# Token-axis Fourier stage: half-spectrum matmuls on the Tensor engine, with even/odd recombination on the Vector engine

A Trainium2 kernel in raw Bass, reviewed for correctness before it was run.

## The reference

~~~python
import jax, jax.numpy as jnp
from jax import lax
import numpy as np
D_MODEL = 1024
BATCH = 1
SEQ = 256
DEPTH = 2
GRID_W = 64
CTX_LEN = 256
N_HEADS = 16
QK_NOPE = 64
QK_ROPE = 32
ROPE_FREQS = QK_ROPE // 4
V_HEAD = 64
Q_LORA = 256
KV_LORA = 128
ROPE_THETA = 10000.0
ATTN_DIM = N_HEADS * V_HEAD
SM_SCALE = (QK_NOPE + QK_ROPE) ** -0.5
Q_BLOCK = 128
F_GROUPS = 4
F_GROUP_DIM = 128
FOURIER_DIM = F_GROUPS * F_GROUP_DIM
OFF_KV = Q_LORA
OFF_KR = OFF_KV + KV_LORA
OFF_F = OFF_KR + QK_ROPE
OFF_G = OFF_F + FOURIER_DIM
IN_COLS = OFF_G + 2 * D_MODEL
D_FF = 2816
N_EXPERTS = 8
TOP_K = 2
D_FF_EXPERT = 3584
N_DENSE = (DEPTH + 1) // 2
N_MOE = DEPTH // 2
ALPHA = (2 * DEPTH) ** 0.25
BETA = (8 * DEPTH) ** -0.25
LN_EPS = 1e-6
RMS_EPS = 1e-6
kernel_name = "hybrid_mla_fnet_moe_diffusion_block"
def _layer_norm_f32(x):
    xf = x.astype(jnp.float32)
    mu = jnp.mean(xf, axis=-1, keepdims=True)
    var = jnp.mean(jnp.square(xf - mu), axis=-1, keepdims=True)
    return (xf - mu) * lax.rsqrt(var + LN_EPS)
def ln_affine(x, g, b):
    return (_layer_norm_f32(x) * g + b).astype(x.dtype)
def ln_modulate(x, shift, scale):
    return (_layer_norm_f32(x) * (1.0 + scale) + shift).astype(x.dtype)
def rms_norm(x, g):
    xf = x.astype(jnp.float32)
    y = xf * lax.rsqrt(jnp.mean(jnp.square(xf), axis=-1, keepdims=True) + RMS_EPS)
    return (y * g).astype(x.dtype)
def axial_rope_tables(n_tokens):
    n_rows = n_tokens // GRID_W
    rows = jnp.repeat(jnp.arange(n_rows), GRID_W)
    cols = jnp.tile(jnp.arange(GRID_W), n_rows)
    pos = jnp.stack([rows, cols], axis=-1).astype(jnp.float32)
    inv_freq = 1.0 / (ROPE_THETA ** (jnp.arange(ROPE_FREQS, dtype=jnp.float32) / ROPE_FREQS))
    ang = pos[..., None] * inv_freq
    return jnp.cos(ang), jnp.sin(ang)
def rope_2d(x, cos, sin):
    xs = x.reshape(x.shape[:-1] + (2, 2, ROPE_FREQS))
    x1, x2 = xs[..., 0, :], xs[..., 1, :]
    c, s = cos.astype(x.dtype), sin.astype(x.dtype)
    out = jnp.stack([x1 * c - x2 * s, x2 * c + x1 * s], axis=-2)
    return out.reshape(x.shape)
def mla_queries(proj, g_q, w_uq, rope):
    lead = proj.shape[:-1]
    q = (rms_norm(proj[..., :Q_LORA], g_q) @ w_uq).reshape(lead + (N_HEADS, QK_NOPE + QK_ROPE))
    qn, qr = q[..., :QK_NOPE], q[..., QK_NOPE:]
    if rope is not None:
        cos, sin = rope
        qr = rope_2d(qr, cos[:, None], sin[:, None])
    return qn, qr
def mla_keys(kv_proj, g_kv, w_uk, w_uv, rope):
    lead = kv_proj.shape[:-1]
    ckv = rms_norm(kv_proj[..., :KV_LORA], g_kv)
    kr = kv_proj[..., KV_LORA:]
    kn = (ckv @ w_uk).reshape(lead + (N_HEADS, QK_NOPE))
    v = (ckv @ w_uv).reshape(lead + (N_HEADS, V_HEAD))
    if rope is not None:
        cos, sin = rope
        kr = rope_2d(kr, cos, sin)
    return kn, kr, v
def attend(qn, qr, kn, kr, v):
    s = jnp.einsum('bqhd,bkhd->bhqk', qn, kn) + jnp.einsum('bqhr,bkr->bhqk', qr, kr)
    p = jax.nn.softmax(s.astype(jnp.float32) * SM_SCALE, axis=-1).astype(v.dtype)
    return jnp.einsum('bhqk,bkhd->bqhd', p, v)
def latent_attention(qn, qr, kn_all, kr_all, v_all):
    b, n = qn.shape[:2]
    nb = n // Q_BLOCK
    def to_blocks(t):
        return jnp.moveaxis(t.reshape((b, nb, Q_BLOCK) + t.shape[2:]), 1, 0)
    out = lax.map(lambda qs: attend(qs[0], qs[1], kn_all, kr_all, v_all), (to_blocks(qn), to_blocks(qr)))
    return jnp.moveaxis(out, 0, 1).reshape(b, n, ATTN_DIM)
def fourier_mix(u):
    b, n, _ = u.shape
    ug = u.reshape(b, n, F_GROUPS, F_GROUP_DIM).astype(jnp.float32)
    z = jnp.fft.fft2(ug, axes=(1, 3), norm="ortho")
    return jnp.real(z).astype(u.dtype).reshape(b, n, FOURIER_DIM)
def mixer_out(proj, attn, w_ao, w_fo, w_out):
    four = fourier_mix(proj[..., OFF_F:OFF_G])
    g_a = jax.nn.sigmoid(proj[..., OFF_G:OFF_G + D_MODEL])
    g_f = jax.nn.sigmoid(proj[..., OFF_G + D_MODEL:])
    merged = g_a * (attn @ w_ao) + g_f * (four @ w_fo)
    return merged @ w_out
def swiglu(h, wg, wu, wd):
    return (jax.nn.silu(h @ wg) * (h @ wu)) @ wd
def moe_ffn(h, w_router, b_router, wg, wu, wd):
    shape = h.shape
    t = h.reshape(-1, shape[-1])
    logits = (t @ w_router).astype(jnp.float32) + b_router.astype(jnp.float32)
    top_v, top_i = lax.top_k(logits, TOP_K)
    w = jax.nn.softmax(top_v, axis=-1)
    combine = jnp.sum(jax.nn.one_hot(top_i, N_EXPERTS, dtype=jnp.float32) * w[..., None], axis=1).astype(h.dtype)
    out = jnp.zeros_like(t)
    for e in range(N_EXPERTS):
        out = out + combine[:, e:e + 1] * swiglu(t, wg[e], wu[e], wd[e])
    return out.reshape(shape)
def setup_inputs(seed: int = 0) -> dict:
    key = jax.random.key(seed)
    ks = jax.random.split(key, 32)
    def nrm(k, shape, scale):
        return jax.random.normal(k, shape, jnp.float32) * scale
    D = D_MODEL
    return {
        "x": nrm(ks[0], (BATCH, SEQ, D), 1.0),
        "c": nrm(ks[1], (BATCH, D), 1.0),
        "ctx": nrm(ks[2], (BATCH, CTX_LEN, D), 1.0),
        "c_ctx": nrm(ks[3], (D,), 1.0),
        "w_mod": nrm(ks[4], (DEPTH, D, 6 * D), 0.5 * D ** -0.5),
        "b_mod": nrm(ks[5], (DEPTH, 6 * D), 0.02),
        "w_in": nrm(ks[6], (DEPTH, D, IN_COLS), D ** -0.5),
        "g_q": 1.0 + nrm(ks[7], (DEPTH, Q_LORA), 0.02),
        "w_uq": nrm(ks[8], (DEPTH, Q_LORA, N_HEADS * (QK_NOPE + QK_ROPE)), Q_LORA ** -0.5),
        "g_kv": 1.0 + nrm(ks[9], (DEPTH, KV_LORA), 0.02),
        "w_uk": nrm(ks[10], (DEPTH, KV_LORA, N_HEADS * QK_NOPE), KV_LORA ** -0.5),
        "w_uv": nrm(ks[11], (DEPTH, KV_LORA, N_HEADS * V_HEAD), BETA * KV_LORA ** -0.5),
        "w_ao": nrm(ks[12], (DEPTH, ATTN_DIM, D), ATTN_DIM ** -0.5),
        "w_fo": nrm(ks[13], (DEPTH, FOURIER_DIM, D), BETA * FOURIER_DIM ** -0.5),
        "w_out": nrm(ks[14], (DEPTH, D, D), BETA * D ** -0.5),
        "ln1_g": 1.0 + nrm(ks[15], (DEPTH, D), 0.02),
        "ln1_b": nrm(ks[16], (DEPTH, D), 0.02),
        "ln2_g": 1.0 + nrm(ks[17], (DEPTH, D), 0.02),
        "ln2_b": nrm(ks[18], (DEPTH, D), 0.02),
        "w_ff_gate": nrm(ks[19], (N_DENSE, D, D_FF), D ** -0.5),
        "w_ff_up": nrm(ks[20], (N_DENSE, D, D_FF), BETA * D ** -0.5),
        "w_ff_down": nrm(ks[21], (N_DENSE, D_FF, D), BETA * D_FF ** -0.5),
        "w_router": nrm(ks[22], (N_MOE, D, N_EXPERTS), D ** -0.5),
        "b_router": nrm(ks[23], (N_MOE, N_EXPERTS), 0.01),
        "w_e_gate": nrm(ks[24], (N_MOE, N_EXPERTS, D, D_FF_EXPERT), D ** -0.5),
        "w_e_up": nrm(ks[25], (N_MOE, N_EXPERTS, D, D_FF_EXPERT), BETA * D ** -0.5),
        "w_e_down": nrm(ks[26], (N_MOE, N_EXPERTS, D_FF_EXPERT, D), BETA * D_FF_EXPERT ** -0.5),
    }
def reference(x, c, ctx, c_ctx, w_mod, b_mod, w_in, g_q, w_uq, g_kv, w_uk, w_uv, w_ao, w_fo, w_out,
              ln1_g, ln1_b, ln2_g, ln2_b, w_ff_gate, w_ff_up, w_ff_down,
              w_router, b_router, w_e_gate, w_e_up, w_e_down):
    n_lat = x.shape[1]
    rope = axial_rope_tables(n_lat)
    def channel_mixer(h, l):
        i = l // 2
        if l % 2 == 0:
            return swiglu(h, w_ff_gate[i], w_ff_up[i], w_ff_down[i])
        return moe_ffn(h, w_router[i], b_router[i], w_e_gate[i], w_e_up[i], w_e_down[i])
    for l in range(DEPTH):
        last = l == DEPTH - 1
        mod_x = jnp.split(jax.nn.silu(c) @ w_mod[l] + b_mod[l], 6, axis=-1)
        mod_x = [m[:, None, :] for m in mod_x]
        mod_c = jnp.split(jax.nn.silu(c_ctx) @ w_mod[l] + b_mod[l], 6, axis=-1)
        sh1x, sc1x, gt1x, sh2x, sc2x, gt2x = mod_x
        sh1c, sc1c, gt1c, sh2c, sc2c, gt2c = mod_c
        h_x = ln_modulate(x, sh1x, sc1x)
        h_c = ln_modulate(ctx, sh1c, sc1c)
        proj_x = h_x @ w_in[l]
        qn_x, qr_x = mla_queries(proj_x, g_q[l], w_uq[l], rope)
        kn_x, kr_x, v_x = mla_keys(proj_x[..., OFF_KV:OFF_F], g_kv[l], w_uk[l], w_uv[l], rope)
        if last:
            kv_c = h_c @ w_in[l][:, OFF_KV:OFF_F]
        else:
            proj_c = h_c @ w_in[l]
            kv_c = proj_c[..., OFF_KV:OFF_F]
        kn_c, kr_c, v_c = mla_keys(kv_c, g_kv[l], w_uk[l], w_uv[l], None)
        attn_x = latent_attention(qn_x, qr_x,
                                  jnp.concatenate([kn_c, kn_x], axis=1),
                                  jnp.concatenate([kr_c, kr_x], axis=1),
                                  jnp.concatenate([v_c, v_x], axis=1))
        y_x = mixer_out(proj_x, attn_x, w_ao[l], w_fo[l], w_out[l])
        x = ln_affine(ALPHA * x + gt1x * y_x, ln1_g[l], ln1_b[l])
        if not last:
            qn_c, qr_c = mla_queries(proj_c, g_q[l], w_uq[l], None)
            attn_c = attend(qn_c, qr_c, kn_c, kr_c, v_c).reshape(ctx.shape[0], ctx.shape[1], ATTN_DIM)
            y_c = mixer_out(proj_c, attn_c, w_ao[l], w_fo[l], w_out[l])
            ctx = ln_affine(ALPHA * ctx + gt1c * y_c, ln1_g[l], ln1_b[l])
        f_x = channel_mixer(ln_modulate(x, sh2x, sc2x), l)
        x = ln_affine(ALPHA * x + gt2x * f_x, ln2_g[l], ln2_b[l])
        if not last:
            f_c = channel_mixer(ln_modulate(ctx, sh2c, sc2c), l)
            ctx = ln_affine(ALPHA * ctx + gt2c * f_c, ln2_g[l], ln2_b[l])
    return x
_drawn_inputs = setup_inputs
def setup_inputs(seed=0):
    import zlib
    import numpy as np
    out = dict(_drawn_inputs(seed))
    spreads = {}
    factors = {'ctx': 8.0,
     'c_ctx': 8.0,
     'b_mod': 8.0,
     'g_q': 8.0,
     'w_uq': 8.0,
     'g_kv': 8.0,
     'w_uk': 8.0,
     'w_uv': 6.343,
     'w_ao': 6.248,
     'b_router': 57.254}
    for name, (base, spread) in spreads.items():
        noise = np.random.default_rng([zlib.crc32(name.encode()), seed]).standard_normal(out[name].shape)
        drawn = base * np.exp(spread * noise) if base else spread * noise
        out[name] = __import__('jax').numpy.asarray(drawn.astype(out[name].dtype))
    for name, factor in factors.items():
        out[name] = (out[name] * factor).astype(out[name].dtype)
    return out
~~~

## The kernel before

This version passed the check below.

Parts that the change does not touch are left out, as marked.

~~~python
from contextlib import ExitStack
import numpy as np
import concourse.bass as bass
from concourse import mybir
ALU = mybir.AluOpType
ACT = mybir.ActivationFunctionType
AX = mybir.AxisListType
F32 = mybir.dt.float32
F32R = mybir.dt.float32r
I32 = mybir.dt.int32
U32 = mybir.dt.uint32
P = 128
D = 1024
KD = D // P
SEQ = 256
CTX = 256
NTOK = SEQ + CTX
TT = NTOK // P
DEPTH = 2
HEADS = 16
NOPE = 64
ROPE = 32
QK = NOPE + ROPE
VH = 64
Q_LORA = 256
KV_LORA = 128
FG = 4
FC = 128
OFF_KV = Q_LORA
OFF_KR = OFF_KV + KV_LORA
OFF_F = OFF_KR + ROPE
OFF_G = OFF_F + FG * FC
HEADS_SIZE = 8 * QK + 4 * NOPE + 4 * VH
D_FF = 2816
FT = D_FF // P
NE = 8
D_FE = 3584
SM_SCALE = float(QK) ** -0.5
ALPHA = float((2 * DEPTH) ** 0.25)
EPS = 1e-6
SLOTS = 4
SLOT = 2048
HIS = 3
SPLIT = ("heads", "ga", "gf", "ao", "fo", "out", "fg", "fu", "fd")
LO_DVE = SLOT * 3 // 4
NFC = D_FE // 512
JOB_CHUNKS = 6 * NFC
E_SLOTS = SLOTS + 2
assert JOB_CHUNKS % E_SLOTS == 0 and JOB_CHUNKS % HIS == 0
SECOND = P // 2
HEAVY = P + SECOND
MID = 2
FEW = {True: {"a": P // 4, "b": P // 4}, MID: {"a": P // 2, "b": P // 4}, False: {"b": P // 2}}
LIGHT = ("a", "b")
MID_SECOND = P // 4
ROWS = {True: (("second", 0, SECOND), ("a", SECOND, P // 4), ("b", SECOND + P // 4, P // 4)),
        MID: (("second", 0, MID_SECOND), ("b", MID_SECOND, P // 4), ("a", SECOND, P // 2)),
        False: (("second", 0, SECOND), ("b", SECOND, P // 2))}
ROW_OF = {two: {c: r0 for c, r0, _ in ROWS[two]} for two in ROWS}
KINDS = ("second", "a", "b")
FIRST_LIGHT = {two: min(ROW_OF[two][c] for c in FEW[two]) for two in ROWS}
NJOB = 2 * NE
NSLOT = 20
C_ID = 0
C_DFTC = C_ID + P
C_DFTT = C_DFTC + 2 * FC
C_COS = C_DFTT + 4 * SEQ
C_SIN = C_COS + NTOK
C_PERM = C_SIN + NTOK
C_SEL = C_PERM + P
C_ONE = C_SEL + 2
C_EPS = C_ONE + 1
C_END = C_EPS + 1
S_C = 0
S_GQ = S_C + 2 * KD
S_GKV = S_GQ + 2 * DEPTH
S_ROUTER = S_GKV + DEPTH
S_BMOD = S_ROUTER + KD * NE
S_END = S_BMOD + DEPTH * 6 * KD
R_IOTA = 0
R_TRI = R_IOTA + P
R_E = R_TRI + P
R_E8 = R_E + NSLOT
R_IOTAH = R_E8 + NJOB
R_IOTAQ = R_IOTAH + P
R_END = R_IOTAQ + P
# ... lines 87 to 94 left out
JOB_ORDER = job_chunks()
CHUNK_OF = {c: n for n, c in enumerate(JOB_ORDER)}
# ... lines 97 to 104 left out
BLOCKS = {True: block_order("aabababab" + "aabbb"), False: block_order("b" * NFC)}
# ... lines 106 to 164 left out
PLANS = {two: expert_plan(two) for two in (True, MID, False)}
CHUNKS = {two: body_chunks(PLANS[two])[0] for two in PLANS}
FREED = {two: body_chunks(PLANS[two])[1] for two in PLANS}
RING_AT = {two: {c: n for n, c in enumerate(CHUNKS[two])} for two in PLANS}
FREED_AT = {two: {c: n for n, c in enumerate(FREED[two])} for two in PLANS}
SHARED = {two: [s for s in PLANS[two] if s[0] in ("gather", "scatter", "turn_sel", "slot_w", "next", "turn") or
                s[0] == "turn2" and two] for two in PLANS}
AHEAD = 2
assert all(CHUNKS[two][n] == ("e", n) for two in PLANS for n in range(AHEAD))
BODY = {two: len(CHUNKS[two]) for two in PLANS}
RING = {True: 9, MID: 9, False: 7}
assert all(BODY[two] % RING[two] == 0 for two in PLANS) and BODY[False] == 2 * JOB_CHUNKS
TURNS = {two: 16 * BODY[two] // RING[two] for two in PLANS}
def ring_chunks(w):
# ... lines 179 to 187 left out
    for l in range(DEPTH):
        w_in = w["w_in"][l]
        in_cols = ((0, Q_LORA), (OFF_KV, KV_LORA + ROPE), (OFF_F, 2 * FC), (OFF_F + 2 * FC, 2 * FC))
        for ch in IN_ORDER[l]:
            rows(("in", l, ch), w_in, KD, *in_cols[ch])
# ... lines 193 to 229 left out
DOWN = [(0, FT % 4)] + [(f, 4) for f in range(FT % 4, FT, 4)]
assert FT % 4 == 2
DOWN_CHUNKS = [(0, 2, (0, 1))] + [(fg, 4, (dh,)) for fg, _ in DOWN[1:] for dh in range(2)]
DOWN_GROUP = [(g, i == 0 or c[0] != DOWN_CHUNKS[i - 1][0], i + 1 == len(DOWN_CHUNKS) or DOWN_CHUNKS[i + 1][0] != c[0])
              for h in range(2) for i, c in enumerate(DOWN_CHUNKS)
              for g in (h * len(DOWN) + [f for f, _ in DOWN].index(c[0]),)]
DOWN_DONE = [max(c for c, (k, _, _) in enumerate(DOWN_GROUP) if k == g) + 1 for g in range(2 * len(DOWN))]
OUT_HALVES = ((1, 0), (1,))
OUT_CHUNKS = (((0, 0), (0, 1), (1, 0), (1, 1)), ((0, 0), (1, 0), (0, 1), (1, 1)))
IN_ORDER = ((0, 1, 2, 3), (0, 2, 3, 1))
MERGE = [(kind, jj) for kind in ("ga", "gf", "ao", "fo") for jj in range(4)]
GATE_BLOCKS = (4, 5, 10, 11)
EARLY_MOD = (0, 2, 1, 3)
FOURIER_MOD = {1: 4, 4: 5}
MERGE_MOD = ({4: 8, 6: 9, 8: 10, 10: 11}, {})
DENSE_MOD = {(fp, 1): fp - 2 for fp in range(2, 10)}
ATT_MOD = ({48: 6, 51: 7}, {24: 8, 26: 9})
LAST_MOD = {10: (0, (2, 3)), 11: (1, (4, 5))}
HEADS_AT = ((2, 18), (2, 10))
HI_LEFT = ((12, 8, 4), (8, 6, 4))
LO_LEFT = ((9, 5, 1), (5, 3, 1))
# ... lines 251 to 283 left out
def build(nc, w, out):
    ctx = ExitStack()
    with ctx:
        def sem(name):
            return ctx.enter_context(nc.semaphore(name))
        const = ctx.enter_context(nc.sbuf_tensor("const", [P, C_END], F32))
        at_const = nc.sbuf_base - 4 * C_END
        small = ctx.enter_context(nc.sbuf_tensor("small", [P, S_END], F32))
        bmod = ctx.enter_context(nc.sbuf_tensor("bmod", [DEPTH * 12, 512], F32))
        x_res = ctx.enter_context(nc.sbuf_tensor("x_res", [P, TT, D], F32))
        at_x = nc.sbuf_base - 4 * TT * D
        w_hi = ctx.enter_context(nc.sbuf_tensor("w_hi", [P, HIS, SLOT], F32R))
        ring = ctx.enter_context(nc.sbuf_tensor("ring", [P, SLOTS, SLOT], F32))
        h_t = ctx.enter_context(nc.sbuf_tensor("h_t", [P, KD, NTOK], F32))
# ... lines 298 to 300 left out
        reg_q = ctx.enter_context(nc.sbuf_tensor("reg_q", [P, 12288], F32))
        at_q = nc.sbuf_base - 4 * 12288
        reg_v = ctx.enter_context(nc.sbuf_tensor("reg_v", [P, 2048], F32))
        at_v = nc.sbuf_base - 4 * 2048
        reg_a = ctx.enter_context(nc.sbuf_tensor("reg_a", [P, 4096], F32))
        at_a = nc.sbuf_base - 4 * 4096
        reg_f = ctx.enter_context(nc.sbuf_tensor("reg_f", [P, 2048], F32))
        at_f = nc.sbuf_base - 4 * 2048
        lat_kv = ctx.enter_context(nc.sbuf_tensor("lat_kv", [P, NTOK], F32))
        at_lat = nc.sbuf_base - 4 * NTOK
        lat_q = ctx.enter_context(nc.sbuf_tensor("lat_q", [P, 2, NTOK], F32))
        reg_p = ctx.enter_context(nc.sbuf_tensor("reg_p", [P, 3, 512], F32))
        at_p = nc.sbuf_base - 4 * 3 * 512
        reg_r = ctx.enter_context(nc.sbuf_tensor("reg_r", [P, 3, NTOK], F32))
        at_r = nc.sbuf_base - 4 * 3 * NTOK
        gate1 = ctx.enter_context(nc.sbuf_tensor("gate1", [P, 2, D], F32))
        gate2 = ctx.enter_context(nc.sbuf_tensor("gate2", [P, 2, D], F32))
        at_gate2 = nc.sbuf_base - 4 * 2 * D
        c_act = ctx.enter_context(nc.sbuf_tensor("c_act", [P, KD, 32], F32))
        modcol = ctx.enter_context(nc.sbuf_tensor("modcol", [P, DEPTH, 4, KD, 2], F32))
        stat = ctx.enter_context(nc.sbuf_tensor("stat", [P, 80], F32))
        bn = stat[:, 0:12].rearrange("p (a b) -> p a b", a=2)
        ln_mv = stat[:, 12:20].rearrange("p (n a) -> p n a", a=2)
        ln_std = stat[:, 20:24]
        ln_rstd = stat[:, 24:28]
        s_top, s_neg, s_sum, s_inv = (stat[:, 28 + 4 * i:32 + 4 * i] for i in range(4))
        c_sigm = stat[:, 48:48 + 2 * KD]
        mod_cols = stat[:, 64:72].rearrange("p (k s) -> p k s", s=2)
        p_last = ctx.enter_context(nc.sbuf_tensor("p_last", [P, 512], F32))
        mod_pm = ctx.enter_context(nc.sbuf_tensor("mod_pm", [P, 2, 512], F32))
        psum = ctx.enter_context(nc.psum_tensor("psum", [P, 8, 512], F32))
        ident = const[:, C_ID:C_ID + P]
        dft_c = const[:, C_DFTC:C_DFTC + 2 * FC]
        dft_t = const[:, C_DFTT:C_DFTT + 4 * SEQ].rearrange("p (t a n) -> p t a n", t=2, a=2)
        cos = const[:, C_COS:C_COS + NTOK]
        sin = const[:, C_SIN:C_SIN + NTOK]
        perm = const[:, C_PERM:C_PERM + P]
        sel = const[:, C_SEL:C_SEL + 2]
        one = const[:, C_ONE:C_ONE + 1]
        eps = const[:, C_EPS:C_EPS + 1]
        b_cols = small[:, S_BMOD:S_END].rearrange("p (l c k) -> p l c k", l=DEPTH, k=4)
        c_raw = small[:, S_C:S_C + 2 * KD].rearrange("p (k s) -> p k s", s=2)
        w_router = small[:, S_ROUTER:S_BMOD].rearrange("p (k e) -> p k e", e=NE)
        q_t = reg_q[:, 0:4096].rearrange("p (b h n) -> p b h n", b=2, h=4)
        k_t = reg_q[:, 4096:8192].rearrange("p (b h n) -> p b h n", b=2, h=4)
        p_t = reg_q[:, 8192:12288].rearrange("p (b h k n) -> p b h k n", b=2, h=2, k=4)
        u_t = reg_q[:, 0:2048].rearrange("p (g n) -> p g n", g=FG)
        squares = reg_q[:, 8192:8192 + 3 * NTOK].rearrange("p (m n) -> p m n", m=3)
        rms = reg_q[:, 8192 + 3 * NTOK:8192 + 5 * NTOK].rearrange("p (m n) -> p m n", m=2)
        dft_1 = reg_q[:, 8192 + 5 * NTOK:8192 + 7 * NTOK].rearrange("p (b t n) -> p b t n", b=2, t=2)
        gates = reg_q[:, 4096:12288].rearrange("p (m n) -> p m n", m=2 * KD)
        merged = h_t
        a_t = reg_q[:, 0:FT * NTOK].rearrange("p (f n) -> p f n", f=FT)
        p_buf = [reg_p[:, 0, :], reg_p[:, 1, :], reg_p[:, 2, :], p_last[:, :]]
        v_sb = reg_v[:, :].rearrange("p (b k n) -> p b k n", b=2, k=4)
        ln_rows = reg_v[:, :].rearrange("p (a n) -> p a n", a=2)
        attn_t = reg_a[:, :].rearrange("p (k n) -> p k n", k=KD)
        z_sb = reg_a[:, 0:2048].rearrange("p (b n) -> p b n", b=2)
        xn = reg_a[:, 2048:4096].rearrange("p (b n) -> p b n", b=2)
        xn_first = reg_a[:, :].rearrange("p (t n) -> p t n", t=TT)
        four_t = reg_f[:, :].rearrange("p (g n) -> p g n", g=FG)
        ff_b = reg_f[:, :].rearrange("p (m n) -> p m n", m=4)
        k_rope = reg_r[:, 0, :]
        q_rope = reg_r[:, 0, :]
        rope_a = reg_r[:, 1, :]
        rope_b = reg_r[:, 2, :]
        def over(name, shape, offset):
            return nc.alloc_sbuf_tensor_at(name, shape, F32R, offset=offset)
        w_lo = over("w_lo", [P, E_SLOTS, SLOT], at_ring)
        e_ring = nc.alloc_sbuf_tensor_at("e_ring", [P, E_SLOTS, SLOT], F32, offset=at_ring)
        h_hi = over("h_hi", [P, KD, NTOK], at_ht)
        h_lo = over("h_lo", [P, KD, NTOK], at_a)
        a_hi = over("a_hi", [P, 2, 4, SEQ], at_a)
        a_lo = over("a_lo", [P, 2, 4, SEQ], at_a + 4 * 2 * 4 * SEQ)
        i_hi = over("i_hi", [P, KD, NTOK], at_q + 4 * 4096)
        i_lo = over("i_lo", [P, KD, NTOK], at_a)
        g_hi = over("g_hi", [P, KD, NTOK], at_q)
        g_lo = over("g_lo", [P, KD, NTOK], at_ht)
        o_hi = [over("o_hi_v", [P, 4, NTOK], at_v), over("o_hi_r", [P, 3, NTOK], at_r),
                over("o_hi_l", [P, 1, NTOK], at_lat)]
        o_lo = over("o_lo", [P, KD, NTOK], at_a)
        O_PARTS = ((0, 4), (4, 7), (7, 8))
        f_hi = over("f_hi", [P, FG, NTOK], at_q)
        f_lo = over("f_lo", [P, FG, NTOK], at_f)
        m_hi = over("m_hi", [P, KD, NTOK], at_q + 4 * 4096)
        m_lo = over("m_lo", [P, KD, NTOK], at_ht)
        xg_hi = over("xg_hi", [P, KD, P], at_a)
        xg_lo = over("xg_lo", [P, KD, P], at_a + 4 * KD * P)
        assert at_r == at_p + 4 * 1536
        at_lo = over("at_lo", [P, 2, 4, P], at_p + 4 * 1024)
        at_hi = over("at_hi", [P, 2, 4, P], at_p + 4 * 2048)
# ... lines 392 to 404 left out
        lat_lo = over("lat_lo", [P, 3, NTOK], at_lat)
        h_ctx = reg_q[:, 8192:10240].rearrange("p (t n) -> p t n", t=2)
        z_of = [None, reg_q[:, 8192:10240].rearrange("p (b n) -> p b n", b=2),
                reg_f[:, :].rearrange("p (b n) -> p b n", b=2), z_sb, z_sb]
        xn_2 = nc.alloc_sbuf_tensor_at("xn_2", [P, 2, D], F32, offset=at_lat)
        xn_of = [xn, reg_q[:, 10240:12288].rearrange("p (b n) -> p b n", b=2), xn_2, xn]
        at = [0]
        def part(n):
            at[0] += n
            return reg_q[:, at[0] - n:at[0]]
        e_sig, e_tmp, e_a = part(512), part(512), part(512)
        e_sig2, e_tmp2, e_a2 = part(256), part(256), part(256)
# ... lines 417 to 544 left out
        kr_done, kr_copied = sem("kr_done"), sem("kr_copied")
        f1_mm, f1_act, f2_mm, f2_dve = sem("f1_mm"), sem("f1_act"), sem("f2_mm"), sem("f2_dve")
        fill_mm, fill_act, fill_dve = sem("fill_mm"), sem("fill_act"), sem("fill_dve")
        rope_cos = sem("rope_cos")
# ... lines 549 to 604 left out
        t0 = [0, 2]
        nq = [NTOK, SEQ]
        plans = [merged_plan(l) for l in range(DEPTH)]
        ln_uses = [(0, 1, range(TT)), (0, 2, (2, 3, 0, 1)), (1, 1, range(TT)), (1, 2, range(2, TT))]
# ... lines 609 to 634 left out
        FIRST_BANK = (0, 2, 6, 0)
        block = ctx.enter_context(nc.Block())
        @block.sync
        def _(sp):
# ... lines 639 to 655 left out
            def load_ln(i, g, b):
                for a, v in ((0, g), (1, b)):
                    dst = ln_last[a] if i == 3 else ln_rows[:, a, :]
                    sp.dma_start(dst, v.partition_broadcast(P)).then_inc(ln_in, 16)
            for n in range(n_static):
                if n == index_of[("in", 0, 0)]:
# ... lines 662 to 717 left out
        def _(pe):
# ... lines 719 to 821 left out
                    for k in range(KD):
                        last = k == KD - 1
                        mm(psum[part0:part0 + m, i, :], v[:, k, c0:c0 + m], h_t[:, k, :], start=(k == 0), stop=last,
                           sig=in_mm if last else None, free=slot_free if last and i else None)
            def input_projection():
                groups = [(0, 0, P), (0, P, P), (1, 0, P), (1, P - 64, 64 + ROPE),
                          (2, 0, P), (2, P, P), (3, 0, P), (3, P, P)]
                for i, (ch, c0, m) in enumerate(groups):
                    v = split_chunk(("in", 0, ch), (KD, 160 if ch == 1 else 256))
                    if 4 <= i < 7:
                        pe.wait_ge(in_act, i - 3)
                    elif i == 7:
                        pe.wait_ge(in_dve, 1)
                    for k in range(KD):
                        if i == 0 and k % 2 == 0:
                            pe.wait_ge(ihi_ok, k // 2 + 1)
                            pe.wait_ge(ilo_ok, k // 2 + 1)
                        last = k == KD - 1
                        mm3(psum[0:m, i % 4, :], [x[:, k, c0:c0 + m] for x in v], (i_hi[:, k, :], i_lo[:, k, :]),
                            start=(k == 0), stop=last, sig=in_mm if last else None, free=w_used if last and i % 2 else None)
            def query_norm(l):
                a = q0[l]
                for k in range(2):
                    mm(psum[:, 4, a:NTOK], one.to_broadcast([P, P]), squares[:, k, a:NTOK], start=(k == 0),
                       stop=(k == 1), sig=rms_mm if k == 1 else None)
            def key_norm(l):
                mm(psum[:, 5, :], one.to_broadcast([P, P]), squares[:, 2, :], start=True, stop=True, sig=rms_mm)
            def key_turn(l):
                pe.wait_ge(in_dve, 5 * l + 1)
                mm(psum[64:96, 6, :], perm[64:96, 64:96], k_rope[64:96, :], start=True, stop=True, sig=kr_perm)
            def first(l, n):
                g, s = (n // 2, n % 2) if l == 0 else (n, 1)
                for t in range(2):
                    mm(psum[:, n % 2, t * 256:(t + 1) * 256],
                       u_t[:, g, s * SEQ + t * P:s * SEQ + (t + 1) * P], dft_c,
                       start=True, stop=True, sig=f1_mm if t == 1 else None)
            def second(l, n):
                pe.wait_ge(f1_act, 8 * l + n + 1)
                if n >= 2:
                    pe.wait_ge(f2_dve, 8 * l + n - 1)
                i = 0
                for t in range(2):
                    for a in range(2):
                        mm(psum[:, 2 + n % 2, 0:SEQ], dft_1[:, n % 2, t, a * FC:(a + 1) * FC], dft_t[:, t, a, :],
                           start=(i == 0), stop=(i == 3), sig=f2_mm if i == 3 else None)
                        i += 1
            def fourier_both():
                pe.wait_ge(in_dve, 5)
                for n in range(2 * FG):
                    if n >= 2:
                        pe.wait_ge(f1_act, n - 1)
                    if n - 2 in FOURIER_MOD:
                        if n - 2 == 1:
                            pe.wait_ge(kr_sum, 1)
                        mod_reduce((0, FOURIER_MOD[n - 2]))
                    if n - 1 in FOURIER_MOD:
                        if n - 1 == 1:
                            pe.wait_ge(rms_act, 2)
                        mod_block((0, FOURIER_MOD[n - 1]))
                    first(0, n)
                    if n >= 1:
                        second(0, n - 1)
                second(0, 2 * FG - 1)
            def fourier_and_keys():
                pe.wait_ge(in_act, 3 + 6)
                pe.wait_ge(z_scaled, norms_before[2] + TT)
                first(1, 0)
                first(1, 1)
                second(1, 0)
                turn_tile(2, 2, 0)
                second(1, 1)
                turn_tile(2, 3, 1)
                query_norm(1)
                project_keys()
                pe.wait_ge(in_act, 10)
                key_norm(1)
                first(1, 2)
                key_turn(1)
                first(1, 3)
                second(1, 2)
                second(1, 3)
            def attention(l):
                plan, tiles, units = plans[l]
                a = q0[l]
                pe.wait_ge(lat_done, 2 * l + 1)
                pe.wait_ge(f2_dve, 8 * l + FG * (2 if l == 0 else 1))
                def latent(i, c0, c1):
                    return lat_hi(l, i)[:, c0:c1], lat_lo[:, 1 + i if i < 2 else 0, c0:c1]
# ... lines 910 to 944 left out
                def score(c):
# ... lines 946 to 951 left out
                    nk = CTX if s == 0 else NTOK
                    at_q = s * SEQ + qt * P
                    mm(psum[:, 2 + c % 2, 0:nk], q_t[0:QK, g % 2, h, at_q:at_q + P], k_t[0:QK, g % 2, h, 0:nk],
                       start=True, stop=True, sig=s_mm)
# ... lines 956 to 965 left out
                def pv(u):
# ... lines 967 to 971 left out
                    for k in range(nt):
                        for h in range(2):
                            c0 = (2 * pair + h) * VH
                            mm(psum[VH * h:VH * h + VH, 6 + u % 2, 0:SEQ], v_sb[:, g % 2, k, c0:c0 + VH],
                               p_t[:, u % 2, h, k, :], start=(k == 0), stop=(k == nt - 1),
                               sig=pv_mm if k == nt - 1 and h == 1 else None, skip_group_check=True)
# ... lines 978 to 1429 left out
        def _(act):
# ... lines 1431 to 1531 left out
            def latent(l, i, bank):
                if i < 2:
                    dst, gcol, c0 = lat_q[:, i, q0[l]:NTOK], S_GQ + 2 * l + i, q0[l]
                else:
                    dst, gcol, c0 = lat_kv[:, :], S_GKV + l, 0
                act.activation(dst, psum[:, bank, c0:NTOK], ACT.Copy, scale=small[:, gcol:gcol + 1])
                act.activation(squares[:, i, c0:NTOK], psum[:, bank, c0:NTOK], ACT.Square).then_inc(in_act, 1)
            def latent_hi(l, i):
# ... lines 1540 to 1552 left out
            def fourier_copy(l, n):
                act.wait_ge(f1_mm, 8 * l + n + 1)
                if n >= 2:
                    act.wait_ge(f2_mm, 8 * l + n - 1)
                act.activation(dft_1[:, n % 2, :, :], psum[:, n % 2, :], ACT.Copy).then_inc(f1_act, 1)
            for l in range(DEPTH):
                a = q0[l]
# ... lines 1560 to 1671 left out
                for u, (kind, jj) in enumerate(MERGE):
# ... lines 1673 to 1682 left out
                    if u == 8:
                        act.wait_ge(g_mm, 32 * l + 16)
                        act.activation(f_hi[:, :, a:NTOK], four_t[:, :, a:NTOK], ACT.Copy).then_inc(fhi_ok, 1)
                    if u >= 13:
                        merged_hi(u - 13)
# ... lines 1688 to 1727 left out
                if l == 0:
# ... lines 1729 to 1741 left out
                    def down_hi(g):
                        fg, n = DOWN[g % len(DOWN)]
                        c0 = SEQ if g < len(DOWN) else 0
                        if g >= 2:
                            act.wait_ge(w_used, q_down + DOWN_DONE[g - 2])
                        act.wait_ge(fa_done, fg + n)
                        act.activation(a_hi[:, g % 2, 0:n, :], a_t[:, fg:fg + n, c0:c0 + SEQ], ACT.Copy).then_inc(as_hi, 1)
                    act.wait_ge(fu_mm, FT)
                    down_hi(0)
# ... lines 1751 to 1873 left out
        def _(dve):
# ... lines 1875 to 1879 left out
            def mod_take(b, banks=(5, 6)):
# ... lines 1881 to 1889 left out
                else:
                    m = {0: 0, 2: 1, 6: 2, 8: 3}[cb - cb % 2]
                    dst = modcol[:, l, m, 4 * (cb % 2):4 * (cb % 2) + 4, :]
                    groups = psum[:, banks[0], :].rearrange("p (k j r) -> p k r j", k=4, j=4)[:, :, 0:2, :]
                    link(dve.reduce_sum(mod_cols, groups, AX.X))
                    bias = b_cols[:, l, cb, :].unsqueeze(2).to_broadcast([P, 4, 2])
                    dve.scalar_tensor_tensor(out=dst, in0=mod_cols, scalar=float(m % 2), in1=bias, op0=ALU.add,
                                             op1=ALU.add).then_inc(mod_done, 1)
            def normalise(n, src, dst, sig):
                dve.bn_stats(bn[:, 0, :], src[:, 0:512])
                link(dve.bn_stats(bn[:, 1, :], src[:, 512:1024]))
                dve.bn_aggr(ln_mv[:, n % 4, :], bn).then_inc(var_ready, 1)
                dve.wait_ge(std_ready, n + 1)
                link(dve.reciprocal(ln_rstd[:, n % 4:n % 4 + 1], ln_std[:, n % 4:n % 4 + 1]))
                dve.tensor_scalar(dst, src, ln_mv[:, n % 4, 0:1], ln_rstd[:, n % 4:n % 4 + 1],
                                  ALU.subtract, ALU.mult).then_inc(sig, 1)
            def low(dst, src, hi):
                return dve.tensor_tensor(dst, src, hi.bitcast(F32), ALU.subtract)
            def latent_lo(l, i):
                dve.wait_ge(lhi_ok, 2 * l + i + 1)
# ... lines 1910 to 1935 left out
            def norm_a(use, t, i, n):
# ... lines 1937 to 1943 left out
                    dve.wait_ge(ln_in, 32 * use)
                dve.scalar_tensor_tensor(out=z, in0=src, scalar=ln_mv[:, n % 4, 0:1], in1=ln_rows[:, 0, :],
                                         op0=ALU.subtract, op1=ALU.mult).then_inc(z_scaled, 1)
                dve.wait_ge(std_ready, n + 1)
                link(dve.reciprocal(ln_rstd[:, n % 4:n % 4 + 1], ln_std[:, n % 4:n % 4 + 1]))
                dve.wait_ge(z_scaled, k + 1)
                dve.scalar_tensor_tensor(out=src, in0=z, scalar=ln_rstd[:, n % 4:n % 4 + 1], in1=ln_rows[:, 1, :],
                                         op0=ALU.mult, op1=ALU.add).then_inc(x_new, 1)
            def norm_b(use, t, i, n):
                at_b = tiles_before[use] + i
                dve.wait_ge(x_new, norms_before[use] + i + 1)
                if at_b >= 2:
                    dve.wait_ge(xn_turned[1], at_b - 1)
                normalise(n, x_res[:, t, :], xn_at(use, t), xn_ready)
            def residual(t, dh, y, gate, read=None):
                cols = slice(dh * 512, (dh + 1) * 512)
                link(dve.tensor_tensor(reg_r[:, dh, :], y, gate[:, t // 2, cols], ALU.mult))
                ins = dve.scalar_tensor_tensor(out=x_res[:, t, cols], in0=x_res[:, t, cols], scalar=ALPHA,
                                               in1=reg_r[:, dh, :], op0=ALU.mult, op1=ALU.add)
                if read is None:
                    link(ins)
                else:
                    ins.then_inc(y_read, 1)
                    dve.wait_ge(y_read, read)
            def norm_chain(use, add):
                l, which, tiles = ln_uses[use]
                n = stats_before[use]
                for step, t in chain(tiles):
                    if step == "A":
                        add(t)
                        norm_a(use, t, t - tiles[0], n)
                    else:
                        norm_b(use, t, t - tiles[0], n)
                        if t > tiles[0]:
                            modulate(l, which, t - 1, tiles_before[use] + t - 1 - tiles[0])
                    n += 1
                modulate(l, which, tiles[-1], tiles_before[use] + len(tiles) - 1)
            def fourier_out(l, n):
                g, s = (n // 2, n % 2) if l == 0 else (n, 1)
                dve.wait_ge(f2_mm, 8 * l + n + 1)
                dve.tensor_copy(four_t[:, g, s * SEQ:(s + 1) * SEQ], psum[:, 2 + n % 2, 0:SEQ]).then_inc(f2_dve, 1)
            def add_half(t, dh):
                dve.wait_ge(fd_mm, (0 if t >= 2 else 4) + 2 * dh + t % 2 + 1)
                residual(t, dh, psum[:, ff_bank(t, dh), :], gate2)
            def add_dense(t):
                add_half(t, 0)
                add_half(t, 1)
            link(dve.memset(c_act[:, :, :], 0.0))
            dve.wait_ge(c_sig, 1)
            dve.tensor_tensor(c_act[:, :, 0:2], c_raw, c_sigm.rearrange("p (k s) -> p k s", s=2), ALU.mult)\
               .then_inc(c_ready, 1)
            def raw_first(t):
                dve.wait_ge(xn_turned[1], t + 1)
                dve.tensor_copy(h_t[:, 4:8, t * P:(t + 1) * P],
                                psum[:, FIRST_BANK[t] + 1, :].rearrange("p (k n) -> p k n", k=4)).then_inc(raw_dve, 1)
            def modulate_first(half):
                dve.wait_ge(mod_done, 2 * half + 2)
                for i, k in enumerate(range(4 * half, 4 * half + 4)):
                    ins = dve.tensor_scalar(h_t[:, k, CTX:NTOK], h_t[:, k, CTX:NTOK], modcol[:, 0, 1, k, 1:2],
                                            modcol[:, 0, 0, k, 1:2], ALU.mult, ALU.add)
                    if i % 2:
                        ins.then_inc(ht_dve, 1)
            for t in range(TT):
                dve.wait_ge(x_in[t], 16)
                normalise(t, x_res[:, t, :], xn_first[:, t, :], xn_ready)
                if t >= 1:
                    raw_first(t - 1)
            mod_take((0, EARLY_MOD[0]))
            raw_first(3)
            mod_take((0, EARLY_MOD[1]))
            dve.wait_ge(raw_act, TT)
            dve.wait_ge(raw_dve, TT)
            def first_lo(j):
                dve.wait_ge(ihi_ok, j + 1)
                low(i_lo[:, 2 * j:2 * j + 2, :], h_t[:, 2 * j:2 * j + 2, :], i_hi[:, 2 * j:2 * j + 2, :]).then_inc(ilo_ok, 1)
            modulate_first(0)
            first_lo(0)
            first_lo(1)
            mod_take((0, EARLY_MOD[2]))
            mod_take((0, EARLY_MOD[3]))
            modulate_first(1)
# ... lines 2025 to 2030 left out
            for l in range(DEPTH):
# ... lines 2032 to 2121 left out
                def values(u):
                    g, pair, s = att[u]
                    dve.wait_ge(pv_mm, 16 * l + u + 1)
                    dve.tensor_copy(attn_t[:, 2 * g + pair, s * SEQ:(s + 1) * SEQ], psum[:, 6 + u % 2, 0:SEQ])\
                       .then_inc(pv_out, 1)
                for step in plan:
# ... lines 2128 to 2150 left out
                for u, (kind, jj) in enumerate(MERGE):
# ... lines 2152 to 2165 left out
                    if u == 8:
                        dve.wait_ge(fhi_ok, l + 1)
                        low(f_lo[:, :, a:NTOK], four_t[:, :, a:NTOK], f_hi[:, :, a:NTOK]).then_inc(flo_ok, 1)
                    if u >= 13:
                        merged_lo(u - 13)
# ... lines 2171 to 2221 left out
                if l == 0:
# ... lines 2223 to 2238 left out
                    def down_lo(g):
                        fg, n = DOWN[g % len(DOWN)]
                        c0 = SEQ if g < len(DOWN) else 0
                        dve.wait_ge(as_hi, g + 1)
                        low(a_lo[:, g % 2, 0:n, :], a_t[:, fg:fg + n, c0:c0 + SEQ], a_hi[:, g % 2, 0:n, :]).then_inc(as_lo, 1)
                    down_lo(0)
                    for c, (g, first, last) in enumerate(DOWN_GROUP):
# ... lines 2246 to 2278 left out
            for t in range(2):
# ... lines 2280 to 2283 left out
                link(dve.tensor_copy(top_if[:, t, :], top_i[:, t, :].bitcast(U32)))
            dve.tensor_tensor(pair_w[:, :, 0], top[:, :, 1], top[:, :, 0], ALU.subtract).then_inc(r_diff, 1)
            for t in range(2):
                for k in range(2):
# ... lines 2288 to 2303 left out
            link(dve.scalar_tensor_tensor(out=key, in0=count, scalar=float(NJOB), in1=job_num, op0=ALU.mult,
                                          op1=ALU.subtract))
            link(dve.tensor_tensor(product[:, 0:NJOB, :], key.unsqueeze(1).to_broadcast([P, NJOB, NJOB]),
                                   key.unsqueeze(2).to_broadcast([P, NJOB, NJOB]), ALU.is_gt))
# ... lines 2308 to 2323 left out
            select(True, 0, lambda b, t: at_first[:, b, t:t + 1])
            def to_slots(dst, v):
                link(dve.tensor_tensor(product, pairs, v.unsqueeze(1).to_broadcast([P, NSLOT, NJOB]), ALU.mult))
                link(dve.reduce_sum(dst, product, AX.X))
            to_slots(job_e, e_of_job)
            dve.tensor_copy(job_ei, job_e)
# ... lines 2330 to 2334 left out
            link(dve.tensor_scalar(n_jobs[:, 2:3], over[:, 4:5], 1.0, None, ALU.max))
            link(dve.tensor_scalar(n_jobs[:, 3:4], over[:, 0:1], n_jobs[:, 2:3], 1.0, ALU.subtract, ALU.max))
            dve.tensor_tensor(over[:, 2:3], over[:, 2:3], n_jobs[:, 2:3], ALU.add)
            link(dve.tensor_tensor(n_jobs[:, 0:1], n_jobs[:, 2:3], n_jobs[:, 3:4], ALU.add))
# ... lines 2339 to 2375 left out
            def outputs_lo(base, i):
                dve.wait_ge(w_ok, i + 1)
                dve.wait_ge(yc_hi_ok, i + 1)
                dve.scalar_tensor_tensor(out=yc_lo[:, :], in0=y_c, scalar=w_slot[:, 1:2], in1=yc_hi[:, :].bitcast(F32),
                                         op0=ALU.mult, op1=ALU.subtract).then_inc(yc_lo_ok, 1)
                dve.wait_ge(w_used, base + n_split)
                for dh in range(2):
# ... lines 2383 to 2529 left out
            for n in range(4):
# ... lines 2531 to 2541 left out
                dve.scalar_tensor_tensor(out=z_sb[:, t, :], in0=src, scalar=ln_mv[:, k % 4, 0:1], in1=ln_last[0],
                                         op0=ALU.subtract, op1=ALU.mult).then_inc(z_scaled, 1)
                dve.wait_ge(std_ready, k + 1)
                link(dve.reciprocal(ln_rstd[:, k % 4:k % 4 + 1], ln_std[:, k % 4:k % 4 + 1]))
# ... lines 2546 to 2549 left out
        def _(pool):
            def split_lo(q):
# ... lines 2552 to 2555 left out
                pool.tensor_tensor(w_lo[:, n % SLOTS, a:size], ring[:, n % SLOTS, a:size],
                                   w_hi[:, q % HIS, a:size].bitcast(F32), ALU.subtract).then_inc(lo_pool, 1)
            for q in range(4):
                split_lo(q)
# ... lines 2560 to 2600 left out
            def lows(two, g):
                for t in range(JOB_CHUNKS):
# ... lines 2603 to 2606 left out
                    pool.tensor_tensor(lo_slot[slot][:, LO_DVE:SLOT], e_slot[slot][:, LO_DVE:SLOT],
                                       w_hi[:, (n_split + t) % HIS, LO_DVE:SLOT].bitcast(F32), ALU.subtract)\
                        .then_inc(lo_pool, 1)
            with pool.Fori(0, twos) as g:
# ... lines 2611 to 2613 left out
def constants():
    c = np.zeros((P, C_END), np.float64)
    c[:, C_ID:C_ID + P] = np.eye(P)
    k = np.arange(FC)
    ang = 2 * np.pi * ((k[:, None] * k[None, :]) % FC) / FC
    c[:, C_DFTC:C_DFTC + FC] = np.cos(ang) / np.sqrt(FC)
    c[:, C_DFTC + FC:C_DFTC + 2 * FC] = np.sin(ang) / np.sqrt(FC)
    k = np.arange(SEQ)
    ang = 2 * np.pi * ((k[:, None] * k[None, :]) % SEQ) / SEQ
    both = np.stack([np.cos(ang), -np.sin(ang)], 1) / np.sqrt(SEQ)
    c[:, C_DFTT:C_DFTT + 4 * SEQ] = both.reshape(2, P, 2, SEQ).transpose(1, 0, 2, 3).reshape(P, -1)
    nf = ROPE // 4
    pos = np.stack([np.arange(SEQ) // 64, np.arange(SEQ) % 64]).astype(np.float32)
    inv = (1.0 / (np.float32(10000.0) ** (np.arange(nf, dtype=np.float32) / nf))).astype(np.float32)
    ang = (pos[:, None, :] * inv[None, :, None]).astype(np.float32).astype(np.float64)
    ang = np.tile(np.repeat(ang[:, None], 2, axis=1).reshape(ROPE, SEQ), (4, 1))
# ... lines 2630 to 2671 left out
_IN_DRAM = ["x", "ctx", "w_mod", "b_mod", "w_in", "w_uk", "w_uv", "w_ao", "w_fo", "w_out", "ln1_g", "ln1_b",
            "ln2_g", "ln2_b", "w_ff_gate", "w_ff_up", "w_ff_down", "b_router"]
def kernel(**inputs):
# ... lines 2675 to 2682 left out
    w = {n: nc.dram_tensor(f"in_{n}", a.shape, F32, kind="ExternalInput").ap() for n, a in arrays.items()}
    out = nc.dram_tensor("out_x", (1, SEQ, D), F32, kind="ExternalOutput").ap()
# ... lines 2685 to 2688 left out
~~~

## The change

The second Fourier stage sums a cosine part, even in the output token index, and a sine part, odd in it. The change therefore computes only columns 0 to 128 of each part, as two accumulation groups side by side in one PSUM bank. The Vector engine copies the odd part to a small SBUF buffer, writes even plus odd to columns 0 to 128, and writes even minus odd backwards into columns 255 to 129. This roughly halves the streamed columns of the stage while the semaphore protocol with its neighbours stays as it was.

~~~diff
--- before.py
+++ after.py
@@ -25,8 +25,9 @@
 Q_LORA = 256
 KV_LORA = 128
 FG = 4
 FC = 128
+HALF = SEQ // 2 + 1
 OFF_KV = Q_LORA
 OFF_KR = OFF_KV + KV_LORA
 OFF_F = OFF_KR + ROPE
 OFF_G = OFF_F + FG * FC
@@ -347,8 +348,9 @@
         u_t = reg_q[:, 0:2048].rearrange("p (g n) -> p g n", g=FG)
         squares = reg_q[:, 8192:8192 + 3 * NTOK].rearrange("p (m n) -> p m n", m=3)
         rms = reg_q[:, 8192 + 3 * NTOK:8192 + 5 * NTOK].rearrange("p (m n) -> p m n", m=2)
         dft_1 = reg_q[:, 8192 + 5 * NTOK:8192 + 7 * NTOK].rearrange("p (b t n) -> p b t n", b=2, t=2)
+        sine = reg_q[:, 8192 + 7 * NTOK:8192 + 7 * NTOK + HALF]
         gates = reg_q[:, 4096:12288].rearrange("p (m n) -> p m n", m=2 * KD)
         merged = h_t
         a_t = reg_q[:, 0:FT * NTOK].rearrange("p (f n) -> p f n", f=FT)
         p_buf = [reg_p[:, 0, :], reg_p[:, 1, :], reg_p[:, 2, :], p_last[:, :]]
@@ -858,14 +860,12 @@
             def second(l, n):
                 pe.wait_ge(f1_act, 8 * l + n + 1)
                 if n >= 2:
                     pe.wait_ge(f2_dve, 8 * l + n - 1)
-                i = 0
-                for t in range(2):
-                    for a in range(2):
-                        mm(psum[:, 2 + n % 2, 0:SEQ], dft_1[:, n % 2, t, a * FC:(a + 1) * FC], dft_t[:, t, a, :],
-                           start=(i == 0), stop=(i == 3), sig=f2_mm if i == 3 else None)
-                        i += 1
+                for a in range(2):
+                    for t in range(2):
+                        mm(psum[:, 2 + n % 2, a * SEQ:a * SEQ + HALF], dft_1[:, n % 2, t, a * FC:(a + 1) * FC],
+                           dft_t[:, t, a, 0:HALF], start=(t == 0), stop=(t == 1), sig=f2_mm if a and t else None)
             def fourier_both():
                 pe.wait_ge(in_dve, 5)
                 for n in range(2 * FG):
                     if n >= 2:
@@ -1980,9 +1980,14 @@
                 modulate(l, which, tiles[-1], tiles_before[use] + len(tiles) - 1)
             def fourier_out(l, n):
                 g, s = (n // 2, n % 2) if l == 0 else (n, 1)
                 dve.wait_ge(f2_mm, 8 * l + n + 1)
-                dve.tensor_copy(four_t[:, g, s * SEQ:(s + 1) * SEQ], psum[:, 2 + n % 2, 0:SEQ]).then_inc(f2_dve, 1)
+                even, odd = (psum[:, 2 + n % 2, a * SEQ:a * SEQ + HALF] for a in range(2))
+                dst = four_t[:, g, s * SEQ:(s + 1) * SEQ]
+                link(dve.tensor_copy(sine, odd))
+                dve.tensor_tensor(dst[:, 0:HALF], even, sine, ALU.add)
+                dve.tensor_tensor(dst[:, SEQ - 1:HALF - 1:-1], even[:, 1:HALF - 1], sine[:, 1:HALF - 1], ALU.subtract)\
+                    .then_inc(f2_dve, 1)
             def add_half(t, dh):
                 dve.wait_ge(fd_mm, (0 if t >= 2 else 4) + 2 * dh + t % 2 + 1)
                 residual(t, dh, psum[:, ff_bank(t, dh), :], gate2)
             def add_dense(t):
~~~

## The check

The check is the build for the chip, then a run in the instruction-level simulator with its race detector on. The run must end, and the outputs must be finite and agree with the reference within bounds. The ways it can end:

A. it passes
B. a data race: two accesses to the same memory (SBUF, PSUM or DRAM) that nothing orders, a PSUM bank conflict among them
C. a semaphore race: a wait that different increments can meet, or an increment or clear that is not ordered with a wait and can change what the wait sees
D. deadlock or hang: instructions wait on each other for ever, whether the build finds the cycle, the simulator stops, or the run times out
E. NaN or inf turns up in an output or on the way
F. wrong values: finite, but they differ from the reference by more than the check allows
G. a read of memory that was never written or still holds another tile's data, or an access out of bounds
H. the build refuses the kernel: no space, an operand or instruction that the hardware rules do not allow, or a check of the builder such as low-precision accumulation
I. the chip stops the program with an error

## The review, before the run

**Algebra and indices.**
- `dft_t` holds cos for a=0 and -sin for a=1, with angles reduced modulo 256. Hence E[256-k] = E[k] and O[256-k] = -O[k].
- `HALF` is 129. The first add fills columns 0..128.
- `dst[:, SEQ - 1:HALF - 1:-1]` is 255 down to 129, 127 elements. `even[:, 1:HALF - 1]` is 1..127, also 127. Element k lands at 256-k, as it must.
- Columns 0 and 128 are written once each, by the first add.

**PSUM layout and groups.**
- The parts occupy columns 0..128 and 256..384 of one 512-column bank.
- The loop is now `for a` outside `for t`, so group a=0 closes before group a=1 opens. The second `start` clears written-bits over the bank but not data, as the Trainium skill's PSUM page states.
- `first` already puts two start/stop groups in one bank and reads both.
- Columns 129..255 and 385..511 are never read.

**Semaphores.**
- `sig=f2_mm if a and t else None` fires once per n, on the last matmul. The waits in `fourier_copy` and `fourier_out` keep their counts.
- `f2_dve` still rises once per n, on the last of three Vector instructions. All PSUM reads precede it, so `pe.wait_ge(f2_dve, 8 * l + n - 1)` still protects the bank two trips later.
- The unsignalled first add relies on in-order completion. `modulate_first` and the two `bn_stats` calls rely on it too.

**New columns in banks 2 and 3.**
- At layer 0 the input projection filled these banks. `pe.wait_ge(in_dve, 5)` precedes all of Fourier and covers their evacuation.
- At layer 1, `in_act` at 9 plays that part.
- Attention scores reuse the banks only after its wait for all of `f2_dve`.

**The `sine` buffer.** It is `reg_q` 11776..11904.
- `dft_1` ends at 11776 exactly. `squares` and `rms` end at 10752, and `a_t` ends at 11264.
- `gates[:, 15]`, the second half of `xn_of[1]`, and `p_t` (b=1, h=1, k=2) do overlap it.
- Gates belong to each layer after its Fourier stage, and `xn_of[1]` to layer 0 after its Fourier stage. Before layer 1 Fourier, the Vector engine has waited on `fd_mm`, which the Tensor engine signals after those transposes.
- `p_t` is filled from attention matmuls, which follow the wait on every `f2_dve`. No overlapping user is live.

**Vector instructions.**
- `link(dve.tensor_copy(sine, odd))` orders the copy before both adds, which closes the read-after-write.
- Each `tensor_tensor` has one PSUM and one SBUF input. Staging the odd part avoids two PSUM inputs, the second of which the Trainium skill's PSUM page says reads as zeros.
- The two output ranges are disjoint.

**Doubtful places.**
- Copy n overwrites `sine` after the second add of n-1 has read it. `second(n)` waits only for trip n-2, so nothing but Vector program order separates the two. This is write-after-read on one in-order engine, and the earlier copy's write is itself linked. It should be accepted, but it is the only possible race.
- The reversed destination slice is the only negative step in the code shown. The Trainium skill's VectorE page gives step ±1 among the fast-mode conditions, so the engine handles it. Whether the builder's slicing and the footprint computation accept it cannot be read here. **This deserves the least trust.**
- The moving operand has 129 columns, an odd count. The operands are plain F32 and the output starts are 4-byte aligned, so nothing shown forbids it.

**Numerics.** The same products are summed in a different order in fp32, plus one final add or subtract. The difference is of rounding size. No uninitialised value is read, since `sine` is written before each use. The only new wait is the link on the Vector engine's own copy, so no cycle forms.

A 66, B 10, C 1, D 1, E 1, F 4, G 3, H 13, I 1

Forecast: A

## The result

The version failed with a data race.

~~~text
RaceCondition: Single-core race (core 0)
WRITE(reg_q) without proper synchronization with prior op READ(reg_q) which is DVE instruction #69, but this WRITE is only synchronized with DVE instructions through #68.
Prior Instruction I-19697 : DVE TensorTensor wait:S[dve_own]>=16 out=[dt.float32@reg_f_set:[[2048, 128], [1, 129]]] in=[dt.float32@psum_set+1024:[[4096, 128], [1, 129]], dt.float32@reg_q_set+11776:[[12288, 128], [1, 129]]] op=AluOpType.add 
Current Instruction I-19700 : DVE TensorCopy wait:S[f2_mm]>=2 out=[dt.float32@reg_q_set+11776:[[12288, 128], [1, 129]]] in=[dt.float32@psum_set+1792:[[4096, 128], [1, 129]]]  update:S[dve_own]++1
~~~

## The repair

A later version passed the same check. Against the failing version:

~~~diff
--- before.py
+++ after.py
@@ -343,19 +343,19 @@
         c_raw = small[:, S_C:S_C + 2 * KD].rearrange("p (k s) -> p k s", s=2)
         w_router = small[:, S_ROUTER:S_BMOD].rearrange("p (k e) -> p k e", e=NE)
         q_t = reg_q[:, 0:4096].rearrange("p (b h n) -> p b h n", b=2, h=4)
         k_t = reg_q[:, 4096:8192].rearrange("p (b h n) -> p b h n", b=2, h=4)
         p_t = reg_q[:, 8192:12288].rearrange("p (b h k n) -> p b h k n", b=2, h=2, k=4)
         u_t = reg_q[:, 0:2048].rearrange("p (g n) -> p g n", g=FG)
         squares = reg_q[:, 8192:8192 + 3 * NTOK].rearrange("p (m n) -> p m n", m=3)
         rms = reg_q[:, 8192 + 3 * NTOK:8192 + 5 * NTOK].rearrange("p (m n) -> p m n", m=2)
         dft_1 = reg_q[:, 8192 + 5 * NTOK:8192 + 7 * NTOK].rearrange("p (b t n) -> p b t n", b=2, t=2)
-        sine = reg_q[:, 8192 + 7 * NTOK:8192 + 7 * NTOK + HALF]
+        sine = reg_q[:, 8192 + 7 * NTOK:8192 + 7 * NTOK + 2 * HALF].rearrange("p (b n) -> p b n", b=2)
         gates = reg_q[:, 4096:12288].rearrange("p (m n) -> p m n", m=2 * KD)
         merged = h_t
         a_t = reg_q[:, 0:FT * NTOK].rearrange("p (f n) -> p f n", f=FT)
         p_buf = [reg_p[:, 0, :], reg_p[:, 1, :], reg_p[:, 2, :], p_last[:, :]]
         v_sb = reg_v[:, :].rearrange("p (b k n) -> p b k n", b=2, k=4)
         ln_rows = reg_v[:, :].rearrange("p (a n) -> p a n", a=2)
         attn_t = reg_a[:, :].rearrange("p (k n) -> p k n", k=KD)
         z_sb = reg_a[:, 0:2048].rearrange("p (b n) -> p b n", b=2)
         xn = reg_a[:, 2048:4096].rearrange("p (b n) -> p b n", b=2)
@@ -1977,21 +1977,24 @@
                         if t > tiles[0]:
                             modulate(l, which, t - 1, tiles_before[use] + t - 1 - tiles[0])
                     n += 1
                 modulate(l, which, tiles[-1], tiles_before[use] + len(tiles) - 1)
             def fourier_out(l, n):
                 g, s = (n // 2, n % 2) if l == 0 else (n, 1)
                 dve.wait_ge(f2_mm, 8 * l + n + 1)
                 even, odd = (psum[:, 2 + n % 2, a * SEQ:a * SEQ + HALF] for a in range(2))
                 dst = four_t[:, g, s * SEQ:(s + 1) * SEQ]
-                link(dve.tensor_copy(sine, odd))
-                dve.tensor_tensor(dst[:, 0:HALF], even, sine, ALU.add)
-                dve.tensor_tensor(dst[:, SEQ - 1:HALF - 1:-1], even[:, 1:HALF - 1], sine[:, 1:HALF - 1], ALU.subtract)\
+                odd_sb = sine[:, n % 2, :]
+                if l or n >= 2:
+                    dve.wait_ge(f2_dve, 8 * l + n - 1)
+                link(dve.tensor_copy(odd_sb, odd))
+                dve.tensor_tensor(dst[:, 0:HALF], even, odd_sb, ALU.add)
+                dve.tensor_tensor(dst[:, SEQ - 1:HALF - 1:-1], even[:, 1:HALF - 1], odd_sb[:, 1:HALF - 1], ALU.subtract)\
                     .then_inc(f2_dve, 1)
             def add_half(t, dh):
                 dve.wait_ge(fd_mm, (0 if t >= 2 else 4) + 2 * dh + t % 2 + 1)
                 residual(t, dh, psum[:, ff_bank(t, dh), :], gate2)
             def add_dense(t):
                 add_half(t, 0)
                 add_half(t, 1)
             link(dve.memset(c_act[:, :, :], 0.0))
             dve.wait_ge(c_sig, 1)
~~~

## Which parts matter

Each of these was run through the same check:

- only the part of the repair at lines 352 to 352 (from `sine = reg_q[:, 8192 + 7 * NTOK:8192 + 7 * NTOK + HALF]`) of the failing version: was refused by the build ("AssertionError: tensor_copy free size mismatch: AP[0] has 258 elements per partition, AP[1] has 129 elements per partition /   line 2690, in kernel: build(nc, w, out) /   line 1873, in build: @block.vector")
- only the part of the repair at lines 1986 to 1988 (from `link(dve.tensor_copy(sine, odd))`) of the failing version: was refused by the build ("IndexError: too many indices for AP: access pattern is 2-dimensional, but 3 were indexed /   line 2693, in kernel: build(nc, w, out) /   line 1873, in build: @block.vector")

## Why

**The fault.** The change gives the Vector engine a scratch buffer that every trip of `fourier_out` writes and reads, with one copy for all trips. Each trip runs these three instructions:

- `link(dve.tensor_copy(sine, odd))` writes `sine`.
- `dve.tensor_tensor(dst[:, 0:HALF], even, sine, ALU.add)` reads it and signals nothing.
- The subtract reads it and raises `f2_dve`.

The `link` orders the copy before its own trip's readers. No wait in the function orders those readers before the next trip's copy.

**How the message arises.** The current instruction waits for `f2_mm` at 2, which is `8 * l + n + 1` for l=0, n=1. It reads `psum_set+1792`, which is 3·512+256, the odd part in bank 3. So it is the copy of trip 1.

The prior instruction is an add that reads `psum_set+1024`, the even part in bank 2, and writes at the start of `reg_f`. That is the first add of trip 0. Both touch `reg_q_set+11776`, which is `sine`.

The add's own wait, `S[dve_own]>=16`, is evidently the link to trip 0's copy. That fits an order that reaches #68, while the add is #69.

The copy's wait on `f2_mm` brings no help from the Tensor engine. `second(0, 1)` waits for `f2_dve` only under `if n >= 2`. Even from trip 2 on, the value `8 * l + n - 1` stands for trip n-2, never trip n-1. The subtract does raise `f2_dve`, but the Vector engine never waits on it in the changed function. The subtract of trip 0 is exposed in the same way; the tool reports one pair.

**The repair.** `sine` becomes two buffers, picked by `n % 2`, so trip n reuses what trip n-2 read. `dve.wait_ge(f2_dve, 8 * l + n - 1)` holds the copy until trip n-2's subtract has completed. At l=1, n=0 the value is 7, which is trip 6 of layer 0, the last user of buffer 0.

The add still has no signal of its own. The signalled instruction after it covers it, and the passing run shows that the checker accepts this. The lifetimes are really separated, so this is a cure. The two buffers end at column 12034 of 12288. The name `odd_sb` and its use in the adds only follow the new shape.

**What the runs do not settle.** Each part alone was refused by the build over shapes, so neither the buffers nor the wait was tested alone. By the code, the Tensor engine's existing wait already gives the n-2 order through `f2_mm` for n ≥ 2. The second buffer might therefore have been enough (not run). Equally, one buffer with a wait for `f2_dve` at `8 * l + n` before each copy but the first would order trip n-1 (not run). The repair's wait on a single buffer would be one trip too weak.

## On a chip

The evidence does not settle whether a chip would give wrong values. The VectorE page that the review cites measures stale data only for a read after a write on the same engine without a semaphore; nothing shown measures a write after a read between two Vector instructions. If a copy did overtake the previous trip's reads, part of `four_t` would be combined with the wrong sine values, and nothing shown says that the chip would report it.

## The review in hindsight

The review found the hazard, the copy of trip n against a reader of trip n-1 (it named the second add, the tool the first), and then waved it through: "This is write-after-read on one in-order engine, and the earlier copy's write is itself linked. It should be accepted, but it is the only possible race." It assumed that program order on one engine counts as ordering for a write after a read. It also counted the link on the copy, which protects that copy's readers and says nothing about when they finish. B got 10.

The code around the change pointed the other way. In `normalise`, `bn_aggr` reads the shared `bn` and signals `var_ready`, and the Vector engine then waits for `std_ready` before it goes on. In `to_slots` the reader of `product` is linked as well as its writer. In `residual` the reader of `reg_r` is linked or followed by a wait on `y_read`. Some of those waits serve other needs too, but each leaves the last reader of a reused scratch finished before the next write. `fourier_out` has no such wait. Putting `8 * l + n - 1` beside a single buffer would have shown that one trip is uncovered.

The place given the least trust, the reversed destination slice, was harmless. It built, and it stands unchanged in the version that passed.

## What to carry to other kernels

When a change adds a scratch buffer that each trip rewrites, check both directions: the write before its readers, and the last reader before the next write. For two compute instructions of the Vector engine, this race detector does not take program order as ordering for the second. Compare the distance covered by each wait, in trips, with the number of buffers: a wait that covers trip n-2 needs at least two buffers. A semaphore raised by the last reader helps only an engine that waits on it, directly or through another engine's wait.
